# A change to a kernel

A Trainium2 kernel in raw Bass. Each change is traced through the code before it is run; then its result is given, and at the end why.

## The inputs

From the reference program:

~~~python
D_MODEL = 1024
BATCH = 1
SEQ = 1024
DEPTH = 2
GRID_W = 64
CTX_LEN = 256
HEAD_DIM = 64
Q_BLOCK = 128
WINDOW = 128
ROPE_THETA = 10000.0
RMS_EPS = 1e-6
GN_EPS = 64e-5
N_EVEN = (DEPTH + 1) // 2
N_ODD = DEPTH // 2
A_HEADS = D_MODEL // (2 * HEAD_DIM)
A_KV_HEADS = A_HEADS // 4
B_HEADS = D_MODEL // (2 * HEAD_DIM)
B_LORA = 64
A_WIDTH = A_HEADS * HEAD_DIM
A_KV_WIDTH = A_KV_HEADS * HEAD_DIM
B_WIDTH = B_HEADS * HEAD_DIM
B_PROJ = 3 * B_WIDTH + 4 * B_LORA
EVEN_IN = A_WIDTH + 2 * A_KV_WIDTH + B_PROJ + A_WIDTH + B_WIDTH
EVEN_MIX = A_WIDTH + B_WIDTH
C_HEADS = D_MODEL // HEAD_DIM
C_KV_HEADS = C_HEADS // 4
C_WIDTH = C_HEADS * HEAD_DIM
C_KV_WIDTH = C_KV_HEADS * HEAD_DIM
ODD_IN = C_WIDTH + 2 * C_KV_WIDTH + C_WIDTH
kernel_name = 'hybrid_dit_gqa_rwkv7_swa_prefix'
_drawn_inputs = setup_inputs
def setup_inputs(seed: int = 0) -> dict:
    key = jax.random.key(seed)
    ks = jax.random.split(key, 27)
    f32 = jnp.float32
    D = D_MODEL
    def nrm(k, shape, s):
        return jax.random.normal(k, shape, f32) * s
    return {
        'x': nrm(ks[0], (BATCH, SEQ, D), 1.0),
        'c': nrm(ks[1], (BATCH, D), 1.0),
        'ctx': nrm(ks[2], (BATCH, CTX_LEN, D), 1.0),
        'c_ctx': nrm(ks[3], (D,), 1.0),
        'w_mod': nrm(ks[4], (DEPTH, D, 3 * D), 0.5 * D ** -0.5),
        'b_mod': nrm(ks[5], (DEPTH, 3 * D), 0.01),
        'g_pre': 1.0 + nrm(ks[6], (DEPTH, D), 0.05),
        'g_post': 1.0 + nrm(ks[7], (DEPTH, D), 0.05),
        'w_in_even': nrm(ks[8], (N_EVEN, D, EVEN_IN), D ** -0.5),
        'w_out_even': nrm(ks[9], (N_EVEN, EVEN_MIX, D), EVEN_MIX ** -0.5),
        'qn_a': 1.0 + nrm(ks[10], (N_EVEN, HEAD_DIM), 0.05),
        'kn_a': 1.0 + nrm(ks[11], (N_EVEN, HEAD_DIM), 0.05),
        'mu_b': jax.random.uniform(ks[12], (N_EVEN, B_PROJ), f32, 0.1, 0.9),
        'w0_b': nrm(ks[13], (N_EVEN, 2, B_WIDTH), 0.5),
        'w2_b': nrm(ks[14], (N_EVEN, 2, B_LORA, B_WIDTH), B_LORA ** -0.5),
        'a0_b': nrm(ks[15], (N_EVEN, 2, B_WIDTH), 0.5),
        'a2_b': nrm(ks[16], (N_EVEN, 2, B_LORA, B_WIDTH), B_LORA ** -0.5),
        'kk_b': 0.85 + nrm(ks[17], (N_EVEN, B_WIDTH), 0.05),
        'ka_b': 1.0 + nrm(ks[18], (N_EVEN, B_WIDTH), 0.05),
        'rk_b': nrm(ks[19], (N_EVEN, B_HEADS, HEAD_DIM), 0.1),
        'gn_w_b': 1.0 + nrm(ks[20], (N_EVEN, B_WIDTH), 0.05),
        'gn_b_b': nrm(ks[21], (N_EVEN, B_WIDTH), 0.01),
        'w_in_odd': nrm(ks[22], (N_ODD, D, ODD_IN), D ** -0.5),
        'w_out_odd': nrm(ks[23], (N_ODD, C_WIDTH, D), C_WIDTH ** -0.5),
        'qn_c': 1.0 + nrm(ks[24], (N_ODD, HEAD_DIM), 0.05),
        'kn_c': 1.0 + nrm(ks[25], (N_ODD, HEAD_DIM), 0.05),
        'sink_c': nrm(ks[26], (N_ODD, C_HEADS), 0.5),
    }
def setup_inputs(seed=0):
    import zlib
    import numpy as np
    out = dict(_drawn_inputs(seed))
    spreads = {}
    factors = {'g_post': 2.842,
     'qn_a': 8.0,
     'kn_a': 8.0,
     'kk_b': 6.764,
     'ka_b': 2.721,
     'gn_w_b': 4.337,
     'gn_b_b': 8.0,
     'qn_c': 8.0,
     'kn_c': 8.0,
     'sink_c': 8.0}
    for name, (base, spread) in spreads.items():
        noise = np.random.default_rng([zlib.crc32(name.encode()), seed]).standard_normal(out[name].shape)
        drawn = base * np.exp(spread * noise) if base else spread * noise
        out[name] = __import__('jax').numpy.asarray(drawn.astype(out[name].dtype))
    for name, factor in factors.items():
        out[name] = (out[name] * factor).astype(out[name].dtype)
    return out
~~~

## The kernel

This version passes the check below. Parts that the changes do not touch are left out, as marked.

~~~python
from contextlib import ExitStack
import numpy as np
import concourse.bass as bass
from concourse import mybir
F32 = mybir.dt.float32
F32R = mybir.dt.float32r
ALU = mybir.AluOpType
ACT = mybir.ActivationFunctionType
AX = mybir.AxisListType.X
AXS = mybir.AxisListType.XY
P = 128
D = 1024
SEQ = 1024
CTX = 256
TOK = SEQ + CTX
NT = TOK // P
NTX = SEQ // P
NTC = CTX // P
KC = D // P
HD = 64
# ... lines 21 to 26 left out
BW = 512
PAIRS = BW // P
CHUNK = 64
NCH = TOK // CHUNK
BPROJ = 1792
NFC = BPROJ // P
# ... lines 33 to 35 left out
DECAY = float(np.exp(-0.5))
NEG = -1e30
BLK = 256
C_ID = 0
C_ONES = C_ID + P
# ... lines 41 to 70 left out
    even = np.arange(0, P, 2)
# ... lines 72 to 83 left out
class Stage:
    def __init__(self, nc, name):
        self.nc, self.name, self.stack, self.signals = nc, name, ExitStack(), []
    def sb(self, name, shape, dt=F32):
        return self.stack.enter_context(self.nc.sbuf_tensor(f"{self.name}_{name}", shape, dt))
    def ps(self, name, shape):
        return self.stack.enter_context(self.nc.psum_tensor(f"{self.name}_{name}", shape, F32))
    def sem(self, name):
        self.signals.append(self.nc.alloc_semaphore(f"{self.name}_{name}"))
        return self.signals[-1]
    def sems(self, *names):
        return [self.sem(n) for n in names]
# ... lines 96 to 110 left out
def two_slots(eng, n, body):
    def pair(i):
        for s in range(2):
            body(i, s, i * 2 + s)
    if n >= 2:
        loop(eng, n // 2, pair)
    if n % 2:
        body(n // 2, 0, n - 1)
def at(i):
    return bass.ds(i, 1)
def modulation(nc, c, c_ctx, w_mod, b_mod, mod):
    NB = 3 * D // 512
    with Stage(nc, "modulation") as st:
# ... lines 124 to 127 left out
        bias = st.sb("bias", [2, 2, 3 * D])
        res = st.sb("res", [2, 2, 3 * D])
        acc = [st.ps(f"acc{s}", [P, 512]) for s in range(2)]
        loaded, sig, silu, stored = st.sems("loaded", "sig", "silu", "stored")
        w_in, summed, added = (st.sems(f"{n}0", f"{n}1") for n in ("w_in", "summed", "added"))
# ... lines 133 to 135 left out
        with nc.Block() as block:
            @block.sync
            def _(sp):
# ... lines 139 to 144 left out
                def load(i, s, b, l):
                    sp.wait_ge(summed[s], i)
                    sp.dma_start(w[:, s], w_mod[l].rearrange("(k p) n -> p k n", p=P)[:, :, bass.ds(b * 512, 512)]
                                 ).then_inc(w_in[s], 16)
# ... lines 149 to 159 left out
            def _(dve):
# ... lines 161 to 163 left out
                def add(i, s, b, l):
                    dve.wait_ge(summed[s], i + 1)
                    cols = bass.ds(b * 512, 512)
# ... lines 167 to 183 left out
def projected(nc, name, l, src_x, src_ctx, g_pre, mod, w, jobs, gains, consts, mu=None):
# ... lines 185 to 187 left out
    NX, NA, NG = 3, 3, 3
# ... lines 189 to 212 left out
    with Stage(nc, name) as st:
# ... lines 214 to 218 left out
        ident = st.sb("ident", [P, P])
# ... lines 220 to 229 left out
        sq = area[:, NX * D:]
# ... lines 231 to 244 left out
        ms, sw, vt = aux[:, 0], aux[:, 1], aux[:, 2]
# ... lines 246 to 254 left out
        out_stored = st.sems(*(f"out_stored{s}" for s in range(NG)))
        if mu is not None:
# ... lines 257 to 261 left out
            half = st.sb("half", [P, NFC])
            mu_in, mu_done, neared, kept, mixed = st.sems("mu_in", "mu_done", "neared", "kept", "mixed")
# ... lines 264 to 285 left out
        with nc.Block() as block:
            @block.sync
            def _(sp):
                def load_x(t):
                    if t >= NX:
                        sp.wait_ge(scaled, t - NX + 1)
                    src = src_x[t * P:(t + 1) * P] if t < NTX else src_ctx[(t - NTX) * P:(t - NTX + 1) * P]
# ... lines 293 to 325 left out
            def _(act):
                act.wait_ge(readied, 2 if mu is not None else 1)
                def first(t):
# ... lines 329 to 340 left out
                def read(u):
                    _, n = seg(u)
                    src = acc[u % NA][:, 0:n]
# ... lines 344 to 354 left out
                    to = xs[:, xs_rank[u] % 2, 0:n]
# ... lines 356 to 400 left out
            def _(pool):
# ... lines 402 to 405 left out
                def add(t):
# ... lines 407 to 414 left out
                def store_mix(j):
                    m, b = mix_rank[j], jobs[j]["b"]
                    pool.wait_ge(mixed, m + 1)
                    dst = jobs[j]["dst"][b]
# ... lines 419 to 427 left out
                    pool.tensor_tensor(ht[:, k % 2, 0:n], xs[:, xs_rank[u] % 2, 0:n], table[:, job_of(u)["which"], t0:t0 + n],
                                       ALU.mult).then_inc(cosined, 1)
# ... lines 430 to 435 left out
                def store_heads(u):
# ... lines 437 to 439 left out
                    for dst, part, rows_ in job_of(u)["to"](t0, n):
                        src = (hs, ls)[part][rows_, k % 2, 0:n].bitcast(F32)
                        if len(dst.shape) == 3:
                            src = src.rearrange("p (t n) -> p t n", n=P)
# ... lines 444 to 485 left out
            def _(dve):
# ... lines 487 to 490 left out
                def first(t):
# ... lines 492 to 501 left out
                def keep_low(t):
                    part = (slice(None), slice(None), slice(t * P, (t + 1) * P))
                    dve.wait_ge(high, t + 1)
                    dve.tensor_tensor(lo[part], tr[t % 2], hi[part].bitcast(F32), ALU.subtract).then_inc(low, 1)
                def split(j):
                    s = j % 2
                    dve.wait_ge(w_in[s], (j // 2 + 1) * 16)
                    if j >= 2:
                        dve.wait_ge(summed, last_of[j - 2] + 1)
                    dve.tensor_copy(whi[:, s], raw[:, s]).then_inc(w_high, 1)
                    dve.wait_ge(w_high, j + 1)
                    dve.tensor_tensor(wlo[:, s], raw[:, s], whi[:, s].bitcast(F32), ALU.subtract).then_inc(w_low, 1)
                def gate(u):
                    _, n = seg(u)
                    s = out_rank[u] % NG
                    dve.wait_ge(sig, gate_rank[u] + 1)
                    if out_rank[u] >= NG:
                        dve.wait_ge(out_stored[s], out_rank[u] // NG * 16)
                    dve.tensor_tensor(outs[:, s, 0:n], acc[u % NA][:, 0:n], xs[:, xs_rank[u] % 2, 0:n], ALU.mult).then_inc(gated, 1)
                def mix_job(j):
# ... lines 522 to 528 left out
                    dve.scalar_tensor_tensor(mix[:, m % 2], near[:], half[:, b:b + 1], mix[:, m % 2], ALU.mult, ALU.add).then_inc(mixed, 1)
                def refine(u):
# ... lines 531 to 537 left out
                    dve.scalar_tensor_tensor(hz[:, 0, 0:n], ms[:, 0:n], HD * EPS, hz[:, 0, 0:n], ALU.add, ALU.mult).then_inc(halved, 1)
                    dve.wait_ge(halved, k + 1)
                    dve.scalar_tensor_tensor(hr[:, 0, 0:n], hz[:, 0, 0:n], -1.5, hr[:, 0, 0:n], ALU.add, ALU.mult).then_inc(refined, 1)
                def head_low(u):
# ... lines 542 to 546 left out
                    dve.tensor_tensor(ls[:, k % 2, 0:n], ho[:, 0:n], hs[:, k % 2, 0:n].bitcast(F32), ALU.subtract).then_inc(split_lo, 1)
                def norm(u):
# ... lines 549 to 551 left out
                    dve.wait_ge(refined, k + 1)
# ... lines 553 to 563 left out
                first(0)
                split(0)
                first(1)
                split(1)
                if mu is not None:
                    dve.wait_ge(mu_in, 16)
                    dve.tensor_scalar(keep[:], mus[:], -1.0, 1.0, ALU.mult, ALU.add).then_inc(mu_done, 1)
                    dve.tensor_scalar(half[:], mus[:], 0.5, None, ALU.mult).then_inc(mu_done, 1)
                for what, i in order:
                    if what == "T":
                        if i + 2 < NT:
                            first(i + 2)
# ... lines 576 to 591 left out
                    if is_kind(i - 2, "rope"):
                        norm(i - 2)
            @block.tensor
            def _(pe):
                pe.wait_ge(loaded, 128)
                def turn(t):
                    pe.wait_ge(shifted, t + 1)
                    if t >= 2:
                        pe.wait_ge(low, t - 1)
                    for k in range(KC):
                        last = pe.transpose(tr[t % 2][:, k, :], xn[:, t % NX, k * P:(k + 1) * P], ident[:])
                    last.then_inc(turned, 1)
                def product(u):
# ... lines 605 to 607 left out
                    pe.wait_ge(low, min(NT, (t0 + n) // P))
# ... lines 609 to 614 left out
                    split_products(pe, acc[u % NA][:, 0:n], lambda k: whi[:, j % 2, k, :], lambda k: wlo[:, j % 2, k, :],
                                   lambda k: hi[:, k, t0:t0 + n], lambda k: lo[:, k, t0:t0 + n]).then_inc(summed, 1)
                def measure(u):
# ... lines 618 to 621 left out
                    if k >= 1:
                        pe.wait_ge(halved, k)
                    pe.matmul(ms[:, 0:n], block1[:], hsq[:, k % 2, 0:n], start=True, stop=True)
                    pe.matmul(sw[:, 0:n], rot[:, job_of(u)["which"]], xs[:, xs_rank[u] % 2, 0:n], start=True, stop=True).then_inc(measured, 1)
                def turn_back(u):
# ... lines 627 to 629 left out
                    if k >= 1:
                        pe.wait_ge(v_moved, k)
                    for c in range(n // P):
                        last = pe.transpose(vt[:, c * P:(c + 1) * P], xs[:, xs_rank[u] % 2, c * P:(c + 1) * P], ident[:])
                    last.then_inc(v_turned, 1)
                for what, i in order:
                    if what == "T":
                        turn(i)
                        continue
                    if i < NU:
                        product(i)
                    if is_kind(i - 1, "rope"):
                        measure(i - 1)
                    if is_kind(i - 1, "value"):
                        turn_back(i - 1)
def decayed_streams(nc, rkvz, w0, w2, a0, a2, k_k, k_a, r_k, consts, streams, wcs, vtok, bonus):
    SPANS = ((0, 512), (512, 512), (1024, 256))
    with Stage(nc, "decay") as st:
        ones = st.sb("ones", [P, P])
        ident = st.sb("ident", [P, P])
        carry = st.sb("carry", [P, 2, TOK])
        tz = st.sb("tz", [P, TOK])
# ... lines 652 to 849 stand in the diff
    ORDER = ([NTX, NTX + 1] + list(range(NTX)), [NTX + 1, NTX] + list(range(NTX))[::-1])
    with Stage(nc, "scan") as st:
        ident = st.sb("ident", [P, P])
        eye = st.sb("eye", [P, HD])
        gmask = st.sb("gmask", [P, 2, 2, CHUNK])
        lmask = st.sb("lmask", [P, LEVELS + 1, CHUNK])
        state = st.sb("state", [P, 2, 2, 4, HD])
        wend = st.sb("wend", [P, 2, 2, 2, 2, NT])
        L = [st.sb(f"L{s}", [P, 2, 2, 4 * P]) for s in range(2)]
        V = [st.sb(f"V{s}", [P, 2, 2 * P]) for s in range(6)]
        RI = [st.sb(f"RI{s}", [P, NU, P]) for s in range(2)]
        LA = [st.sb(f"LA{s}", [P, NU, 2, HD]) for s in range(2)]
        LB = st.sb("LB", [P, NU, HD])
        DG = st.sb("DG", [P, NU, HD])
        AV = [st.sb(f"AV{s}", [P, NU, P]) for s in range(3)]
        off = [st.sb(f"off{s}", [P, LEVELS, NU, HD]) for s in range(2)]
        X = [st.sb(f"X{s}", [P, NU, HD]) for s in range(2)]
        XT = [st.sb(f"XT{s}", [P, NU, HD]) for s in range(3)]
        Y = [st.sb(f"Y{s}", [P, NU, HD]) for s in range(2)]
        PD = [st.sb(f"PD{s}", [P, NU, P]) for s in range(2)]
        YO = [st.sb(f"YO{s}", [P, 2, 4, HD]) for s in range(2)]
        EQ = [st.sb(f"EQ{s}", [P, NU, P]) for s in range(2)]
        U = [st.sb(f"U{s}", [P, NU, 2, P]) for s in range(4)]
# ... lines 873 to 875 left out
        sums = [st.ps(f"sums{d}", [P, 2, 4, HD]) for d in range(2)]
        ident_in, masks_in, zero_in, wend_in, eyes_in = st.sems("ident_in", "masks_in", "zero_in", "wend_in", "eyes_in")
        (turned, turn_read, gram_in, gram_read, shifted, diagonal, started, off_done, av_in, av_read, x0_in, x0_read,
         p_in, p_read, eq_in, eq_read, z_in, state_new, out_read) = st.sems(
            "turned", "turn_read", "gram_in", "gram_read", "shifted", "diagonal", "started", "off_done", "av_in", "av_read",
            "x0_in", "x0_read", "p_in", "p_read", "eq_in", "eq_read", "z_in", "state_new", "out_read")
        l_in, r_in, stored, y_in, y_read, xy_in, x_less, yx_in, xt_less = (st.sems(f"{n}0", f"{n}1") for n in (
            "l_in", "r_in", "stored", "y_in", "y_read", "xy_in", "x_less", "yx_in", "xt_less"))
        v_in = st.sems(*(f"v_in{s}" for s in range(6)))
        def half_of(c):
            return slice(c * HD, (c + 1) * HD)
        def unit(h, d, g):
# ... lines 888 to 899 left out
        with nc.Block() as block:
            @block.sync
            def _(sp):
                def load_streams(j):
                    s, r = j % 2, j % 2
                    for d in range(2):
                        for g in range(2):
                            sp.dma_start(L[s][:, d, g], streams[d, 2 * r + g, :, tile(j, d)]).then_inc(l_in[s], 16)
                def load_values(j):
                    s, r = j % 6, j % 2
                    for d in range(2):
                        sp.dma_start(V[s][:, d], vtok[tile(j, d) * P:(tile(j, d) + 1) * P, 2 * r * P:2 * (r + 1) * P]
                                     ).then_inc(v_in[s], 16)
                def load_reads(j):
                    s, r = j % 2, j % 2
                    for d in range(2):
                        for g in range(2):
                            for c in range(2):
                                sp.dma_start(
                                    RI[s][half_of(c), unit(0, d, g):NU:4, half_of(c)],
                                    streams[d, 2 * r + g, :, tile(j, d), c * CHUNK:(c + 1) * CHUNK].rearrange(
# ... lines 921 to 927 left out
                sp.dma_start(ident[:], consts[:, C_ID:C_ID + P]).then_inc(ident_in, 16)
                load_streams(0)
                sp.dma_start(gmask[:].rearrange("p a b n -> p (a b n)"), consts[:, C_GRAM:C_GRAM + 4 * CHUNK]).then_inc(masks_in, 16)
                sp.dma_start(lmask[:].rearrange("p a n -> p (a n)"), consts[:, C_HALF:C_HALF + (LEVELS + 1) * CHUNK]
                             ).then_inc(masks_in, 16)
                sp.dma_start(eye[:], consts[:, C_SUM:C_SUM + HD]).then_inc(masks_in, 16)
# ... lines 934 to 936 left out
                for s in range(2):
                    for c in range(2):
                        for h in range(2):
                            for d in range(2):
                                u = unit(h, d, 0)
                                sp.dma_start(RI[s][half_of(c), u:u + 2, half_of(1 - c)],
                                             consts[0:HD, C_ID:C_ID + HD][:, None, :].to_broadcast([HD, 2, HD])).then_inc(eyes_in, 16)
                load_reads(0)
                sp.dma_start(state[:].rearrange("p a b c n -> p (a b c n)"), consts[:, C_ZERO:C_ZERO + 16 * HD]).then_inc(zero_in, 16)
                with nc.allow_non_contiguous_dma(reason="one decay per chunk and feature"):
                    for c in range(2):
                        for d in range(2):
                            for h in range(2):
                                for r in range(2):
                                    for g in range(2):
                                        sp.dma_start(wend[half_of(1 - c), d, r, h, g, :],
                                                     wcs[d][2 * r + g, half_of(h), c]).then_inc(wend_in, 16)
# ... lines 954 to 970 left out
            def _(pool):
                pool.wait_ge(masks_in, 48)
                def masks(j):
                    s = j % 2
                    triangles = LA[s][:, :, 0, :]
                    pool.wait_ge(shifted, j + 1)
# ... lines 977 to 982 left out
                    pool.tensor_tensor(XT[j % 3][:], eye[:, None, :].to_broadcast([P, NU, HD]), DG[:],
                                       ALU.subtract).then_inc(started, 1)
# ... lines 985 to 992 left out
            def _(act):
                def turned_out(j, f):
                    src = gram[:, f % 2].rearrange("p (q h k) -> p h q k", q=4, h=2)
# ... lines 996 to 1000 left out
                    for c in range(2):
                        if f == 0:
                            to = AV[j % 3][half_of(1 - c), :, 0:HD]
                        else:
                            to = U[j % 4][half_of(c), :, f - 1, half_of(1 - c)]
# ... lines 1006 to 1017 left out
                def first(j):
# ... lines 1019 to 1069 left out
            def _(dve):
# ... lines 1071 to 1101 left out
                def read(j, x):
# ... lines 1103 to 1106 left out
                    for d in range(2):
                        half = half_of(1 - (x ^ d))
# ... lines 1109 to 1137 left out
            def _(pe):
# ... lines 1139 to 1155 left out
                def grams(j, d):
# ... lines 1157 to 1161 left out
                    for g in range(2):
                        for b in range(2):
                            for c in range(2):
                                for h in range(2):
                                    x = L[s][half_of(h), d, g].rearrange("p (f n) -> p f n", f=4)
                                    to = (g * 2 + b) * P
# ... lines 1168 to 1170 left out
                def first(j):
# ... lines 1172 to 1225 left out
                def p(j):
                    s = j % 2
                    pe.wait_ge(xt_less[s], climbed(j, LEVELS, LEVELS))
                    for x in range(2):
                        dst = (small, wide)[x][s][:].rearrange("p (u a) n -> p u (a n)", a=2)
# ... lines 1231 to 1235 left out
                def eq_one(j, x, u, c):
                    s = j % 2
                    dst = (small, wide)[x][s][:].rearrange("p (u a) n -> p u (a n)", a=2)
# ... lines 1239 to 1275 left out
                def z(j, x):
# ... lines 1277 to 1284 left out
                    for h in range(2):
                        for g in range(2):
                            for n in range(3):
                                for d in range(2):
                                    u, half = unit(h, d, g), half_of(x ^ d)
                                    for o in range(2):
                                        to, cols = sums[d][half_of(o), x, h * 2 + g, :], half_of(o)
# ... lines 1292 to 1344 left out
def attention(nc, name, qst, kst, vrows, consts, orows, ngroups, units, edge=None, sink=None, prepare=None):
# ... lines 1346 to 1351 left out
    spans = [1 if len(x) < 8 else 2 for x in tiles_of]
# ... lines 1353 to 1367 left out
    with Stage(nc, name) as st:
        ident = st.sb("ident", [P, P])
        ones = st.sb("ones", [P, P])
# ... lines 1371 to 1418 left out
                def load(i):
                    u, s = units[i], i % NSLOT
                    if i >= NSLOT:
                        sp.wait_ge(turned_in, base[i - NSLOT + 1])
                    src = qst[u["tile"], u["group"]]
                    sp.dma_start(Q[:, s].bitcast(F32), src).then_inc(q_in[s], 16)
                    sp.dma_start(QM[0:HD, s].bitcast(F32), src[0:HD]).then_inc(qm_in[s], 16)
# ... lines 1426 to 1643 left out
def closing(nc, name, l, orows, gates, tiles, sides, w_hi, w_lo, consts, g_post, mod, rwkv=None):
# ... lines 1645 to 1647 left out
    NL, NG = 4, 3
    with Stage(nc, name) as st:
        ident = st.sb("ident", [P, P])
# ... lines 1651 to 1663 left out
        (loaded, readied, gained, multiplied, turned, high, low, summed, squared, rooted, inverted, scaled, added) = st.sems(
            "loaded", "readied", "gained", "multiplied", "turned", "high", "low", "summed", "squared", "rooted", "inverted",
            "scaled", "added")
# ... lines 1667 to 1694 left out
                def load(i):
                    t, s = tiles[i], i % NL
                    if i >= NL:
                        sp.wait_ge(turned, i - NL + 1)
                    if rwkv:
                        for d in range(2):
                            sp.dma_start(y[:, s, d * BW:(d + 1) * BW], ydir[d][t * P:(t + 1) * P]).then_inc(y_in[s], 16)
                        sp.dma_start(v[:, s], vtok[t * P:(t + 1) * P]).then_inc(y_in[s], 16)
                        sp.dma_start(bo[:, s], bonus[:, :, t * P:(t + 1) * P].rearrange("q p n -> p q n")).then_inc(y_in[s], 16)
                    sp.dma_start(o[:, s, 0:OW], orows[t * P:(t + 1) * P]).then_inc(o_in[s], 16)
# ... lines 1705 to 1787 left out
                def bonus_of(i):
                    s = i % NL
                    pool.wait_ge(y_in[s], (i // NL + 1) * 64)
                    pool.wait_ge(bon_read, i + 1)
                    pool.tensor_tensor(heads_of(v[:, s], 8), heads_of(v[:, s], 8),
                                       bsum[:, i % 2, :, None].to_broadcast([P, 8, HD]), ALU.mult).then_inc(bonused, 1)
                    pool.wait_ge(bonused, i + 1)
                    pool.tensor_tensor(v[:, s], v[:, s], gb[:], ALU.add).then_inc(v_done, 1)
# ... lines 1796 to 1924 left out
    rkvz = scratch("rkvz", NFC, P, TOK)
    streams = scratch("streams", 2, PAIRS, P, NT, 4 * P)
    wcs, vtok = scratch("wcs", 2, PAIRS, P, 2, NT), scratch("vtok", TOK, BW)
    bonus, ydir = scratch("bonus", PAIRS, P, TOK), scratch("ydir", 2, TOK, BW)
# ... lines 1929 to 1934 left out
    x, ctx, consts = a["x"][0], a["ctx"][0], a["consts"]
# ... lines 1936 to 2011 left out
~~~

## The check

Each version is built for the chip and then run in the instruction-level simulator with its race detector on. The run must end, and the outputs must be finite and agree with the reference within bounds. A version can fail by a data race, a semaphore race, a deadlock, NaN or inf, wrong values, a read of memory that it has not written, or a refusal by the build. The simulator fills memory that was never written with NaN and refuses most reads of bytes that still belong to an earlier tile. The race detector takes semaphore waits and drains, with what follows from them, as order. Queue order serves between TensorE's matmuls and transposes, except in the row-tile case below; on another engine it does not order a compute instruction's write after an earlier compute instruction's read, whatever the distance. It also counts as data races, when nothing orders them, two engines on one PSUM bank and 32-partition quadrant, reads included; two matmuls from different row tiles of one tiling mode into one bank and quadrant; and two Pool instructions in which different Q7 cores both read or both write the same 16 partitions, the cores being counted from each operand's start partition. A wait on an engine's compute instruction covers its earlier compute instructions. Most reads of SBUF or PSUM bytes last written under another tensor's name are refused, padding included.

## Change 1, to the kernel above

~~~diff
--- before.py
+++ after.py
@@ -652,198 +652,248 @@
         za = st.sb("za", [P, TOK])
         w0c = st.sb("w0c", [P, 2, PAIRS])
         a0c = st.sb("a0c", [P, 2, PAIRS])
-        kkc, kac, rkc, kan = (st.sb(n, [P, PAIRS]) for n in ("kkc", "kac", "rkc", "kan"))
+        kkc, kac, rkc, kan, kkn = (st.sb(n, [P, PAIRS]) for n in ("kkc", "kac", "rkc", "kan", "kkn"))
         rkv = st.sb("rkv", [P, 2, 3, TOK])
         w2s = st.sb("w2s", [P, 2, P])
         a2s = st.sb("a2s", [P, 2, P])
         sq = st.sb("sq", [P, TOK])
         norm = st.sb("norm", [P, TOK])
         kk = st.sb("kk", [P, TOK])
-        sig, rate, cum, before, e_in, e_to, e_from = (
-            st.sb(n, [P, TOK]) for n in ("sig", "rate", "cum", "before", "e_in", "e_to", "e_from"))
+        root = st.sb("root", [P, TOK])
+        rate, sig, cum, before, e_in, e_to, e_from = (
+            st.sb(n, [P, TOK]) for n in ("rate", "sig", "cum", "before", "e_in", "e_to", "e_from"))
         b_, km = st.sb("b", [P, TOK]), st.sb("km", [P, 2, TOK])
-        out = st.sb("out", [P, NT, 4 * P])
-        tot = st.sb("tot", [P, 2, NT])
+        out = st.sb("out", [P, 2, NT, 4 * P])
+        tot = st.sb("tot", [P, 2, 2, NT])
         vt = st.sb("vt", [P, NT, P])
         bon = st.sb("bon", [P, TOK])
         even = st.ps("even", [P, 3 * 512])
         odd = st.ps("odd", [P, 3 * 512])
-        loaded, ready, zin, tanhed = st.sems("loaded", "ready", "zin", "tanhed")
+        loaded, ready, prepared, zin, tanhed = st.sems("loaded", "ready", "prepared", "zin", "tanhed")
         rkv_in = st.sems("rkv_in0", "rkv_in1")
+        out_stored, tot_stored = (st.sems(f"{n}0", f"{n}1") for n in ("out_stored", "tot_stored"))
+        (squared, even_in, odd_in, even_read, odd_read, clamped, rooted, halved, newton, refined, unit, summed, shifted, exp_in,
+         exp_to, exp_from, mixed, km_done, b_made, r_done, a_done, k_done, b_done, totals, bon_sum, bon_done, bon_stored,
+         v_stored) = st.sems(
+            "squared", "even_in", "odd_in", "even_read", "odd_read", "clamped", "rooted", "halved", "newton", "refined", "unit",
+            "summed", "shifted", "exp_in", "exp_to", "exp_from", "mixed", "km_done", "b_made", "r_done", "a_done", "k_done",
+            "b_done", "totals", "bon_sum", "bon_done", "bon_stored", "v_stored")
         def by_tile(ap):
             return ap.rearrange("p (t n) -> p t n", n=P)
-        names = ("squared", "even_in", "odd_in", "even_read", "odd_read", "clamped", "inverted", "unit",
-                 "rated", "summed", "shifted", "exp_in", "exp_to", "exp_from", "r_done", "a_done", "mixed", "km_done",
-                 "k_done", "b_made", "b_done", "totals", "out_stored", "bon_sum", "bon_done", "bon_stored",
-                 "sig_used", "v_stored", "tot_stored")
-        S = {n: st.sem(n) for n in names}
         with nc.Block() as block:
             @block.sync
             def _(sp):
-                sp.dma_start(ones[:], consts[:, C_ONES:C_ONES + P]).then_inc(loaded, 16)
-                sp.dma_start(ident[:], consts[:, C_ID:C_ID + P]).then_inc(loaded, 16)
-                sp.dma_start(tz[:], rkvz[12]).then_inc(zin, 16)
-                sp.dma_start(za[:], rkvz[13]).then_inc(loaded, 16)
+                def load(b):
+                    s, cols = b % 2, slice(b * P, (b + 1) * P)
+                    if b >= 2:
+                        sp.wait_ge(bon_done, b - 1)
+                    sp.dma_start(rkv[:, s, 1], rkvz[b + PAIRS]).then_inc(rkv_in[s], 16)
+                    sp.dma_start(w2s[:, s], w2.rearrange("d r n -> (d r) n")[:, cols]).then_inc(rkv_in[s], 16)
+                    sp.dma_start(a2s[:, s], a2.rearrange("d r n -> (d r) n")[:, cols]).then_inc(rkv_in[s], 16)
+                    for n in (0, 2):
+                        sp.dma_start(rkv[:, s, n], rkvz[b + n * PAIRS]).then_inc(rkv_in[s], 16)
                 with nc.allow_non_contiguous_dma(reason="columns of 512 values"):
+                    for dst, src in ((kkc, k_k), (kac, k_a), (rkc, r_k)):
+                        sp.dma_start(dst[:], src.rearrange("(c p) -> p c", p=P)).then_inc(loaded, 16)
                     for d in range(2):
                         sp.dma_start(w0c[:, d], w0[d].rearrange("(c p) -> p c", p=P)).then_inc(loaded, 16)
                         sp.dma_start(a0c[:, d], a0[d].rearrange("(c p) -> p c", p=P)).then_inc(loaded, 16)
-                    for dst, src in ((kkc, k_k), (kac, k_a), (rkc, r_k)):
-                        sp.dma_start(dst[:], src.rearrange("(c p) -> p c", p=P)).then_inc(loaded, 16)
-                def load(i, s, b):
-                    sp.wait_ge(S["bon_done"], i * 2)
-                    cols = bass.ds(b * P, P)
-                    sp.dma_start(w2s[:, s], w2.rearrange("d r n -> (d r) n")[:, cols]).then_inc(rkv_in[s], 16)
-                    sp.dma_start(a2s[:, s], a2.rearrange("d r n -> (d r) n")[:, cols]).then_inc(rkv_in[s], 16)
-                    for n in range(3):
-                        sp.dma_start(rkv[:, s, n], rkvz[at(b + n * PAIRS)].rearrange("a p n -> (a p) n")
-                                     ).then_inc(rkv_in[s], 16)
-                two_slots(sp, PAIRS, load)
+                sp.dma_start(ones[:], consts[:, C_ONES:C_ONES + P]).then_inc(loaded, 16)
+                sp.dma_start(tz[:], rkvz[12]).then_inc(zin, 16)
+                sp.dma_start(za[:], rkvz[13]).then_inc(loaded, 16)
+                sp.dma_start(ident[:], consts[:, C_ID:C_ID + P]).then_inc(loaded, 16)
+                for b in range(PAIRS):
+                    load(b)
             @block.scalar
             def _(act):
+                def norm_of(b):
+                    s = b % 2
+                    act.wait_ge(rkv_in[s], b // 2 * 80 + 80)
+                    if b >= 1:
+                        act.wait_ge(refined, b)
+                    act.activation(sq[:], rkv[:, s, 1], ACT.Square, scale=kkc[:, b:b + 1]).then_inc(squared, 1)
+                    act.wait_ge(clamped, b + 1)
+                    if b >= 1:
+                        act.wait_ge(unit, b)
+                    act.activation(root[:], norm[:], ACT.Abs_reciprocal_sqrt).then_inc(rooted, 1)
+                    act.wait_ge(rooted, b + 1)
+                    act.activation(sq[:], root[:], ACT.Square, scale=0.5 ** 0.5).then_inc(halved, 1)
+                def gates_of(b, d):
+                    n = 2 * b + d
+                    act.wait_ge(odd_in, b * 3 + d + 1)
+                    if n >= 1:
+                        act.wait_ge(shifted, n)
+                    act.activation(rate[:], odd[:, 0:TOK], ACT.Sigmoid, bias=w0c[:, d, b:b + 1]).then_inc(odd_read, 1)
+                    act.wait_ge(even_in, b * 3 + d + 2)
+                    if n >= 1:
+                        act.wait_ge(b_made, n)
+                    act.activation(sig[:], even[:, 0:TOK], ACT.Sigmoid, bias=a0c[:, d, b:b + 1]).then_inc(even_read, 1)
+                def exponentials(b, d):
+                    n = 2 * b + d
+                    act.wait_ge(summed, n + 1)
+                    if n >= 1:
+                        act.wait_ge(r_done, n)
+                    act.activation(e_to[:], cum[:], ACT.Exp, scale=-DECAY).then_inc(exp_to, 1)
+                    if n >= 1:
+                        act.wait_ge(b_done, n)
+                    act.activation(e_from[:], cum[:], ACT.Exp, scale=DECAY).then_inc(exp_from, 1)
+                    act.wait_ge(shifted, n + 1)
+                    if n >= 1:
+                        act.wait_ge(a_done, n)
+                    act.activation(e_in[:], before[:], ACT.Exp, scale=-DECAY).then_inc(exp_in, 1)
+                    act.wait_ge(exp_to, n + 1)
+                    if n >= 2:
+                        act.wait_ge(tot_stored[d], b * 16)
+                    first = CHUNK - 1 if d == 0 else 0
+                    act.activation(tot[:, d].rearrange("p c t -> p t c"), e_to[:, first::CHUNK].rearrange("p (t c) -> p t c", c=2),
+                                   ACT.Copy).then_inc(totals, 1)
+                    act.wait_ge(totals, n + 1)
+                    act.dma_start(wcs[d][b], tot[:, d]).then_inc(tot_stored[d], 16)
                 act.wait_ge(zin, 16)
                 act.activation(tz[:], tz[:], ACT.Tanh).then_inc(tanhed, 1)
-                act.wait_ge(ready, 4)
-                def step(i, s, b):
-                    act.wait_ge(rkv_in[s], i * 80 + 80)
-                    act.wait_ge(S["even_in"], b * 3)
-                    act.activation(sq[:], rkv[:, s, 1], ACT.Square, scale=kkc[:, at(b)]).then_inc(S["squared"], 1)
-                    act.wait_ge(S["even_in"], b * 3 + 1)
-                    act.wait_ge(S["unit"], b)
-                    act.activation(norm[:], even[:, 0:TOK], ACT.Sqrt).then_inc(S["even_read"], 1)
-                    for d in range(2):
-                        n = b * 2 + d
-                        act.wait_ge(S["odd_in"], b * 3 + d + 1)
-                        act.wait_ge(S["b_made"], n)
-                        act.activation(rate[:], odd[:, 0:TOK], ACT.Sigmoid, bias=w0c[:, d, at(b)]).then_inc(S["odd_read"], 1)
-                        act.wait_ge(S["even_in"], b * 3 + d + 2)
-                        act.wait_ge(S["mixed"], n)
-                        act.activation(sig[:], even[:, 0:TOK], ACT.Sigmoid, bias=a0c[:, d, at(b)]).then_inc(S["even_read"], 1)
-                        act.wait_ge(S["summed"], n + 1)
-                        act.wait_ge(S["r_done"], n)
-                        act.activation(e_to[:], cum[:], ACT.Exp).then_inc(S["exp_to"], 1)
-                        act.wait_ge(S["b_done"], n)
-                        act.activation(e_from[:], cum[:], ACT.Exp, scale=-1.0).then_inc(S["exp_from"], 1)
-                        act.wait_ge(S["shifted"], n + 1)
-                        act.wait_ge(S["a_done"], n)
-                        act.activation(e_in[:], before[:], ACT.Exp).then_inc(S["exp_in"], 1)
-                        act.wait_ge(S["exp_to"], n + 1)
-                        act.wait_ge(S["tot_stored"], n * 16)
-                        first = CHUNK - 1 if d == 0 else 0
-                        act.activation(tot[:].rearrange("p c t -> p t c"), e_to[:, first::CHUNK].rearrange("p (t c) -> p t c", c=2),
-                                       ACT.Copy).then_inc(S["totals"], 1)
-                        act.wait_ge(S["totals"], n + 1)
-                        act.dma_start(wcs[d][at(b)].rearrange("a p c t -> (a p) c t"), tot[:]).then_inc(S["tot_stored"], 16)
-                    act.wait_ge(S["odd_in"], b * 3 + 3)
-                    act.wait_ge(S["v_stored"], b * 16)
-                    act.activation(vt[:].rearrange("p t n -> p (t n)"), odd[:, 0:TOK], ACT.Copy).then_inc(S["odd_read"], 1)
-                    act.wait_ge(S["odd_read"], b * 3 + 3)
-                    act.dma_start(vtok.rearrange("(t p) n -> p t n", p=P)[:, :, bass.ds(b * P, P)], vt[:]
-                                  ).then_inc(S["v_stored"], 16)
-                two_slots(act, PAIRS, step)
-                act.wait_ge(S["v_stored"], PAIRS * 16)
-                act.wait_ge(S["tot_stored"], PAIRS * 32)
+                act.wait_ge(loaded, 160)
+                norm_of(0)
+                for b in range(PAIRS):
+                    gates_of(b, 0)
+                    exponentials(b, 0)
+                    gates_of(b, 1)
+                    exponentials(b, 1)
+                    act.wait_ge(odd_in, b * 3 + 3)
+                    if b >= 1:
+                        act.wait_ge(v_stored, b * 16)
+                    act.activation(vt[:].rearrange("p t n -> p (t n)"), odd[:, 0:TOK], ACT.Copy).then_inc(odd_read, 1)
+                    act.wait_ge(odd_read, b * 3 + 3)
+                    act.dma_start(vtok.rearrange("(t p) n -> p t n", p=P)[:, :, b * P:(b + 1) * P], vt[:]).then_inc(v_stored, 16)
+                    if b + 1 < PAIRS:
+                        norm_of(b + 1)
+                act.wait_ge(v_stored, PAIRS * 16)
+                for d in range(2):
+                    act.wait_ge(tot_stored[d], PAIRS * 16)
             @block.gpsimd
             def _(pool):
                 pool.memset(carry[:], 1.0).then_inc(ready, 1)
+                pool.wait_ge(ready, 1)
+                pool.memset(carry[:, 0, ::CHUNK], 0.0).then_inc(ready, 1)
                 pool.wait_ge(ready, 2)
-                pool.memset(carry[:, 0, ::CHUNK], 0.0).then_inc(ready, 1)
                 pool.memset(carry[:, 1, CHUNK - 1::CHUNK], 0.0).then_inc(ready, 1)
-                def step(i, s, b):
+                for b in range(PAIRS):
                     for d in range(2):
-                        n = b * 2 + d
-                        pool.wait_ge(rkv_in[s], i * 80 + 80)
-                        pool.wait_ge(S["exp_to"], n + 1)
-                        pool.wait_ge(S["out_stored"], n * 16)
-                        pool.tensor_tensor(out[:, :, 0:P], by_tile(rkv[:, s, 0]), by_tile(e_to[:]), ALU.mult).then_inc(S["r_done"], 1)
-                        pool.wait_ge(S["r_done"], n + 1)
-                        pool.wait_ge(S["a_done"], n + 1)
-                        pool.wait_ge(S["k_done"], n + 1)
-                        pool.wait_ge(S["b_done"], n + 1)
-                        pool.dma_start(streams[d][at(b)].rearrange("a p t n -> (a p) t n"), out[:]
-                                       ).then_inc(S["out_stored"], 16)
-                    pool.wait_ge(S["bon_done"], b + 1)
-                    pool.dma_start(bonus[at(b)].rearrange("a p n -> (a p) n"), bon[:]).then_inc(S["bon_stored"], 16)
-                two_slots(pool, PAIRS, step)
-                pool.wait_ge(S["out_stored"], PAIRS * 32)
-                pool.wait_ge(S["bon_stored"], PAIRS * 16)
+                        n = 2 * b + d
+                        pool.wait_ge(r_done, n + 1)
+                        pool.wait_ge(a_done, n + 1)
+                        pool.wait_ge(k_done, n + 1)
+                        pool.wait_ge(b_done, n + 1)
+                        pool.dma_start(streams[d][b], out[:, d]).then_inc(out_stored[d], 16)
+                    pool.wait_ge(bon_done, b + 1)
+                    pool.dma_start(bonus[b], bon[:]).then_inc(bon_stored, 16)
+                for d in range(2):
+                    pool.wait_ge(out_stored[d], PAIRS * 16)
+                pool.wait_ge(bon_stored, PAIRS * 16)
             @block.vector
             def _(dve):
-                dve.wait_ge(loaded, 16 * 10)
-                dve.tensor_scalar(kan[:], kac[:], -1.0, 1.0, ALU.mult, ALU.add).then_inc(ready, 1)
-                dve.wait_ge(ready, 4)
-                def step(i, s, b):
-                    k = rkv[:, s, 1]
-                    dve.wait_ge(rkv_in[s], i * 80 + 80)
-                    dve.wait_ge(S["even_read"], b * 3 + 1)
-                    dve.tensor_scalar(norm[:], norm[:], 1e-12, None, ALU.max).then_inc(S["clamped"], 1)
-                    dve.wait_ge(S["clamped"], b + 1)
-                    dve.reciprocal(norm[:], norm[:]).then_inc(S["inverted"], 1)
-                    dve.wait_ge(S["inverted"], b + 1)
-                    dve.scalar_tensor_tensor(kk[:], k, kkc[:, at(b)], norm[:], ALU.mult, ALU.mult).then_inc(S["unit"], 1)
-                    for d in range(2):
-                        n = b * 2 + d
-                        back = slice(None, None, 1 if d == 0 else -1)
-                        dve.wait_ge(S["odd_read"], b * 3 + d + 1)
-                        dve.tensor_scalar(rate[:], rate[:], -DECAY, None, ALU.mult).then_inc(S["rated"], 1)
-                        dve.wait_ge(S["rated"], n + 1)
-                        dve.wait_ge(S["exp_from"], n)
-                        dve.tensor_tensor_scan(cum[:, back], carry[:, d, back], rate[:, back], 0.0,
-                                               ALU.mult, ALU.add).then_inc(S["summed"], 1)
-                        dve.wait_ge(S["summed"], n + 1)
-                        dve.wait_ge(S["exp_in"], n)
-                        dve.tensor_tensor(before[:], cum[:], rate[:], ALU.subtract).then_inc(S["shifted"], 1)
-                        dve.wait_ge(S["even_read"], b * 3 + d + 2)
-                        if d == 0:
-                            dve.wait_ge(S["bon_sum"], b)
-                        dve.tensor_scalar(km[:, d], sig[:], kac[:, at(b)], kan[:, at(b)],
-                                          ALU.mult, ALU.add).then_inc(S["mixed"], 1)
-                        dve.wait_ge(S["mixed"], n + 1)
-                        dve.wait_ge(S["unit"], b + 1)
-                        dve.tensor_tensor(b_[:], kk[:], sig[:], ALU.mult).then_inc(S["b_made"], 1)
-                        dve.tensor_tensor(km[:, d], km[:, d], k, ALU.mult).then_inc(S["km_done"], 1)
-                        dve.wait_ge(S["exp_in"], n + 1)
-                        dve.wait_ge(S["out_stored"], n * 16)
-                        dve.tensor_tensor(out[:, :, P:2 * P], by_tile(kk[:]), by_tile(e_in[:]), ALU.mult).then_inc(S["a_done"], 1)
-                        dve.wait_ge(S["km_done"], n + 1)
-                        dve.wait_ge(S["exp_from"], n + 1)
-                        dve.tensor_tensor(out[:, :, 3 * P:4 * P], by_tile(km[:, d]), by_tile(e_from[:]), ALU.mult).then_inc(S["k_done"], 1)
-                        dve.wait_ge(S["b_made"], n + 1)
-                        last = dve.tensor_tensor(out[:, :, 2 * P:3 * P], by_tile(b_[:]), by_tile(e_from[:]), ALU.mult)
-                        last.then_inc(S["b_done"], 1)
-                    dve.wait_ge(S["bon_stored"], b * 16)
-                    dve.wait_ge(S["km_done"], b * 2 + 2)
-                    dve.tensor_tensor(bon[:], km[:, 0], km[:, 1], ALU.add).then_inc(S["bon_sum"], 1)
-                    dve.wait_ge(S["bon_sum"], b + 1)
-                    dve.wait_ge(S["r_done"], b * 2 + 2)
-                    dve.wait_ge(S["odd_in"], b * 3 + 3)
-                    dve.scalar_tensor_tensor(bon[:], rkv[:, s, 0], rkc[:, at(b)], bon[:], ALU.mult, ALU.mult
-                                             ).then_inc(S["bon_done"], 1)
-                two_slots(dve, PAIRS, step)
+                def clamp(b):
+                    dve.wait_ge(even_in, b * 3 + 1)
+                    if b >= 1:
+                        dve.wait_ge(newton, b)
+                    dve.tensor_scalar(norm[:], even[:, 0:TOK], 1e-24, None, ALU.max).then_inc(clamped, 1)
+                def unit_keys(b):
+                    dve.wait_ge(halved, b + 1)
+                    dve.tensor_tensor(norm[:], norm[:], sq[:], ALU.mult).then_inc(newton, 1)
+                    dve.wait_ge(newton, b + 1)
+                    dve.scalar_tensor_tensor(sq[:], norm[:], -1.5, root[:], ALU.add, ALU.mult).then_inc(refined, 1)
+                    dve.wait_ge(refined, b + 1)
+                    dve.scalar_tensor_tensor(kk[:], rkv[:, b % 2, 1], kkn[:, b:b + 1], sq[:], ALU.mult, ALU.mult).then_inc(unit, 1)
+                def sums(b, d):
+                    n = 2 * b + d
+                    back = slice(None, None, 1 if d == 0 else -1)
+                    dve.wait_ge(odd_read, b * 3 + d + 1)
+                    if n >= 1:
+                        dve.wait_ge(exp_from, n)
+                    dve.tensor_tensor_scan(cum[:, back], carry[:, d, back], rate[:, back], 0.0, ALU.mult, ALU.add).then_inc(summed, 1)
+                    dve.wait_ge(summed, n + 1)
+                    if n >= 1:
+                        dve.wait_ge(exp_in, n)
+                    dve.tensor_tensor(before[:], cum[:], rate[:], ALU.subtract).then_inc(shifted, 1)
+                def products(b, d):
+                    n, s, to = 2 * b + d, b % 2, out[:, d]
+                    dve.wait_ge(even_read, 2 * b + d + 1)
+                    dve.wait_ge(unit, b + 1)
+                    dve.tensor_tensor(b_[:], kk[:], sig[:], ALU.mult).then_inc(b_made, 1)
+                    if d == 0 and b >= 1:
+                        dve.wait_ge(bon_sum, b)
+                    dve.tensor_scalar(km[:, d], sig[:], kac[:, b:b + 1], kan[:, b:b + 1], ALU.mult, ALU.add).then_inc(mixed, 1)
+                    dve.wait_ge(mixed, n + 1)
+                    dve.tensor_tensor(km[:, d], km[:, d], rkv[:, s, 1], ALU.mult).then_inc(km_done, 1)
+                    if b >= 1:
+                        dve.wait_ge(out_stored[d], b * 16)
+                    dve.wait_ge(exp_to, n + 1)
+                    dve.tensor_tensor(to[:, :, 0:P], by_tile(rkv[:, s, 0]), by_tile(e_to[:]), ALU.mult).then_inc(r_done, 1)
+                    dve.wait_ge(exp_from, n + 1)
+                    dve.wait_ge(b_made, n + 1)
+                    dve.tensor_tensor(to[:, :, 2 * P:3 * P], by_tile(b_[:]), by_tile(e_from[:]), ALU.mult).then_inc(b_done, 1)
+                    dve.wait_ge(km_done, n + 1)
+                    dve.tensor_tensor(to[:, :, 3 * P:4 * P], by_tile(km[:, d]), by_tile(e_from[:]), ALU.mult).then_inc(k_done, 1)
+                    dve.wait_ge(exp_in, n + 1)
+                    dve.tensor_tensor(to[:, :, P:2 * P], by_tile(kk[:]), by_tile(e_in[:]), ALU.mult).then_inc(a_done, 1)
+                def bonus_of(b):
+                    if b >= 1:
+                        dve.wait_ge(bon_stored, b * 16)
+                    dve.tensor_tensor(bon[:], km[:, 0], km[:, 1], ALU.add).then_inc(bon_sum, 1)
+                    dve.wait_ge(bon_sum, b + 1)
+                    dve.wait_ge(odd_in, b * 3 + 3)
+                    dve.scalar_tensor_tensor(bon[:], rkv[:, b % 2, 0], rkc[:, b:b + 1], bon[:], ALU.mult, ALU.mult).then_inc(bon_done, 1)
+                dve.wait_ge(loaded, 160)
+                dve.tensor_scalar(kan[:], kac[:], -1.0, 1.0, ALU.mult, ALU.add).then_inc(prepared, 1)
+                dve.tensor_scalar(kkn[:], kkc[:], -1.0, None, ALU.mult).then_inc(prepared, 1)
+                dve.wait_ge(prepared, 2)
+                dve.wait_ge(ready, 3)
+                clamp(0)
+                sums(0, 0)
+                unit_keys(0)
+                for b in range(PAIRS):
+                    products(b, 0)
+                    sums(b, 1)
+                    products(b, 1)
+                    if b + 1 < PAIRS:
+                        clamp(b + 1)
+                    bonus_of(b)
+                    if b + 1 < PAIRS:
+                        sums(b + 1, 0)
+                        unit_keys(b + 1)
             @block.tensor
             def _(pe):
-                pe.wait_ge(loaded, 16 * 10)
-                pe.wait_ge(tanhed, 1)
+                pe.wait_ge(loaded, 160)
                 def spans(out_, lhs, rhs):
                     for t0, n in SPANS:
                         last = pe.matmul(out_[:, t0:t0 + n], lhs, rhs[:, t0:t0 + n], start=True, stop=True)
                     return last
-                def step(i, s, b):
-                    pe.wait_ge(S["squared"], b + 1)
-                    pe.wait_ge(S["even_read"], b * 3)
-                    spans(even, ones[:], sq).then_inc(S["even_in"], 1)
-                    pe.wait_ge(rkv_in[s], i * 80 + 80)
+                def squares(b):
+                    pe.wait_ge(squared, b + 1)
+                    if b >= 1:
+                        pe.wait_ge(even_read, b * 2)
+                    spans(even, ones[:], sq).then_inc(even_in, 1)
+                def loras(b, d):
+                    half, s = slice(d * HD, (d + 1) * HD), b % 2
+                    pe.wait_ge(rkv_in[s], b // 2 * 80 + 80)
+                    if b >= 1 or d >= 1:
+                        pe.wait_ge(odd_read, b * 3 + d)
+                    spans(odd, w2s[half, s], tz[half]).then_inc(odd_in, 1)
+                    if d == 0:
+                        pe.wait_ge(clamped, b + 1)
+                    else:
+                        pe.wait_ge(even_read, b * 2 + 1)
+                    spans(even, a2s[half, s], za[half]).then_inc(even_in, 1)
+                pe.wait_ge(tanhed, 1)
+                squares(0)
+                for b in range(PAIRS):
                     for d in range(2):
-                        half = slice(d * HD, (d + 1) * HD)
-                        pe.wait_ge(S["odd_read"], b * 3 + d)
-                        spans(odd, w2s[half, s], tz[half]).then_inc(S["odd_in"], 1)
-                        pe.wait_ge(S["even_read"], b * 3 + d + 1)
-                        spans(even, a2s[half, s], za[half]).then_inc(S["even_in"], 1)
-                    pe.wait_ge(S["odd_read"], b * 3 + 2)
+                        loras(b, d)
+                    pe.wait_ge(odd_read, b * 3 + 2)
                     for t in range(NT):
-                        last = pe.transpose(odd[:, t * P:(t + 1) * P], rkv[:, s, 2, t * P:(t + 1) * P], ident[:])
-                    last.then_inc(S["odd_in"], 1)
-                two_slots(pe, PAIRS, step)
+                        last = pe.transpose(odd[:, t * P:(t + 1) * P], rkv[:, b % 2, 2, t * P:(t + 1) * P], ident[:])
+                    last.then_inc(odd_in, 1)
+                    if b + 1 < PAIRS:
+                        squares(b + 1)
 def chunked_scan(nc, streams, wcs, vtok, consts, ydir):
     NU = 8
     NG = NT * 2
~~~

### Trace

1. The diff in order.
 - Allocations: adds `kkn`, `root` (5120 B), doubles `out` (40960 B) and `tot` by direction. `even` and `odd` stay three banks each.
 - Semaphores: `prepared`, `rooted`, `halved`, `newton`, `refined` are new; `out_stored` and `tot_stored` become per-direction pairs.
 - sync: order of loads; `load(b)` unrolled over four pairs.
 - scalar: `norm_of`, `gates_of`, `exponentials`; the scale -DECAY moves into the Exp; the Sqrt becomes `Abs_reciprocal_sqrt`.
 - gpsimd: only memsets and DMAs remain; the r product moves to the Vector engine.
 - vector: `clamp`, `unit_keys`, `sums`, `products`, `bonus_of`, in a new order.
 - tensor: `squares` and `loras`, with `squares(b + 1)` at the end of a trip.

2. Space. Adding up the printed tensors: ones, ident and carry 11264; tz, za 10240; small columns 144; rkv 30720; w2s, a2s 2048; sq, norm, kk, root 20480; seven streams 35840; b 5120; km 10240; out 40960; tot 160; vt, bon 10240. The total is 177456 B, far below about 208 KiB. PSUM uses six of eight banks.

3. Counts for the loads. `loaded` gets 3 + 4 + ones + za + ident = 10 DMAs, 160, as waited. `rkv_in[s]` gets five DMAs, 80 per load; waits are `b // 2 * 80 + 80`, so 80, 80, 160, 160. `load(2)` waits `bon_done` 1. `bonus_of(0)` waits `odd_in` 3, which covers all PE reads of rkv, w2s and a2s, and earlier Vector reads are covered by `bon_done`. ScalarE's Square of pair 0 precedes `halved`, which the Vector engine awaited. The reuse is ordered.

4. Does the Vector engine read rkv without a wait on `rkv_in`? `unit_keys` waits `halved`, which ScalarE posts after its own `rkv_in` wait, so the order follows.

5. Pool memsets: `ready` goes 1, 2, 3 with a wait before each later memset, and the Vector engine waits 3. `kan` and `kkn` have `prepared` 2. Both closed.

6. PSUM counts. `even_in` per pair: squares 3b+1, loras 3b+2 and 3b+3. `clamp(b)` waits 3b+1; `gates_of` waits 3b+d+2. Writes of `even`: `squares(b)` waits `even_read` 2b, `loras(b,0)` waits `clamped` b+1, `loras(b,1)` waits `even_read` 2b+1. `odd_read` runs 3 per pair, and PE's waits on it are 3b, 3b+1, 3b+2. No two engines meet in one bank unordered.

7. Arithmetic. With s in norm and r in root, newton gives s·r²/2, refined gives (that − 1.5)·r, and `kkn` = −`kkc` restores the sign. The floor 1e-24 on s matches 1e-12 on its root. Dropping -DECAY from rate and putting it into the Exp scales is linear through the scan: e_to uses -DECAY, e_from +DECAY. Values agree.

8. Is sq overwritten early? Before its first write of sq, `norm_of(b)` waits on the Vector engine only for `refined` b, while `unit` of pair b−1 reads sq afterwards. For b = 1, however, ScalarE has passed `gates_of(0,1)`, which waits `b_made` 1; that product follows unit(0) on the Vector engine. Covered.

9. norm: `clamp(b)` waits `newton` b, but refined of pair b−1 reads norm later. The Vector engine itself waited `refined` before `unit`, so that read is over.

10. e_from: the new order is `b_done` first, then the k product, which also reads e_from. ScalarE's rewrite waits `b_done` n, which misses the k product of n−1. Yet `exponentials` first waits `summed` n+1, and the scan of n follows all of products n−1 on the Vector engine. Covered.

11. sig: the same inversion happens here. `products` issues `dve.tensor_tensor(b_[:], kk[:], sig[:], ALU.mult).then_inc(b_made, 1)` and afterwards `dve.tensor_scalar(km[:, d], sig[:], kac[:, b:b + 1], ...).then_inc(mixed, 1)`. Both read sig. ScalarE rewrites it behind `act.wait_ge(b_made, n)`. The removed version waited `S["mixed"], n` for sig. Does another wait cover `mixed`?

12. Case n = 1, `gates_of(0,1)`. ScalarE's waits up to the sig write are `clamped` 1, `summed` 1, `shifted` 1, `odd_in` 2, `even_in` 3, `b_made` 1, plus its own `rooted`, `exp_to` and `totals`.
 - The Vector order is clamp(0), sums(0,0), unit_keys(0), products(0,0). `clamped`, `summed` and `shifted` of value 1 all come before products.
 - `b_made` 1 is the first product and covers only earlier instructions; `mixed` is the next one.
 - `even_in` 3 comes from `loras(0,1)`, whose waits are `rkv_in`, `odd_read` 1 and `even_read` 1, all without the Vector engine's products.
 Nothing orders the read of sig by the km instruction before ScalarE's second Sigmoid write.

13. Timing of that pair. `b_made` 1 releases ScalarE while the Vector engine starts the 1280-element km pass; for b = 0 no `bon_sum` wait stands between. The Trainium skill's overview says engines run in parallel unless a semaphore joins them, so overlap is real when the matmuls are already done.

14. Case n = 2, `gates_of(1,0)`: `norm_of(1)` waited `clamped` 2, and clamp(1) follows products(0,1), so the km read of n = 1 is covered. The case n = 3 repeats step 12 with `b_made` 3 and `shifted` 3 (from sums(1,0)), again uncovered. So the gap recurs at every d = 1, four times.

15. Remaining rewrites. kk: unit(1) follows the wait on `bon_sum` 1, later than the a product. cum: the scan of n follows `exp_in` n, which needed `shifted` n. out: `out_stored[d]` b·16 per half. tot and vt: own stored semaphores. e_to: `r_done` plus the `totals` wait. Closed.

16. Deadlock: clamp(0) needs squares(0); sums(0,0) needs gates_of(0,0); unit_keys(0) needs `halved`; bonus_of(0) needs `odd_in` 3, released by `odd_read` 2. clamp(1) comes after exponentials(0,1), on which norm_of(1) does not depend backwards. No cycle.

17. Weighing: space, counts, values and progress hold. The one fault is the write of sig against the km read on the Vector engine, unordered from the first pair on in every schedule, and the race detector goes by semaphore order. The forecast is a data race on sig between ScalarE and VectorE at n = 1.

Verdict before the run: it fails with a data race (chance of passing: 4 in 100).

### Result

The version failed with a data race.

~~~text
RaceCondition: Single-core race (core 0)
WRITE(decay_sig) without proper synchronization with prior op READ(decay_sig) which is DVE instruction #245, but this WRITE is only synchronized with DVE instructions through #244.
Prior Instruction I-4694 : DVE TensorScalarPtr out=[dt.float32@decay_km_set:[[2560, 128], [1, 1280]]] in=[dt.float32@decay_sig_set:[[1280, 128], [1, 1280]], dt.float32@decay_kac_set:[[4, 128], [1, 1]], dt.float32@decay_kan_set:[[4, 128], [1, 1]]] op0=AluOpType.mult reverse0=False op1=AluOpType.add reverse1=False apply_transpose=False is_tensor_scalar_addr=False is_scalar_tensor_tensor=False is_tensor_tensor_scan=False negate_second_output=False  update:S[decay_mixed]++1
Current Instruction I-4441 : ACT Activation wait:S[decay_b_made]>=1 out=[dt.float32@decay_sig_set:[[1280, 128], [1, 1280]]] in=[dt.float32@decay_even_set:[[1536, 128], [1, 1280]], dt.float32@decay_a0c_set+4:[[8, 128], [1, 1]], 1, 0] func=ActivationFunctionType.Sigmoid  update:S[decay_even_read]++1
~~~

## Trying a fix

Step 12 found this fault: DVE #245 (I-4694) is the km `tensor_scalar` reading `sig` and posting `mixed`. I-4441 is the second Sigmoid, whose `decay_b_made` >= 1 reaches only #244. The rewrite must wait for `mixed`, which the change dropped and which also covers the `b_` product.

~~~diff
--- before.py
+++ after.py
@@ -727,5 +727,5 @@
                     act.wait_ge(even_in, b * 3 + d + 2)
                     if n >= 1:
-                        act.wait_ge(b_made, n)
+                        act.wait_ge(mixed, n)
                     act.activation(sig[:], even[:, 0:TOK], ACT.Sigmoid, bias=a0c[:, d, b:b + 1]).then_inc(even_read, 1)
                 def exponentials(b, d):
~~~

`mixed` n is posted by the last Vector reader of `sig` in step n-1 and covers the earlier `b_made` product, so every rewrite is ordered. It depends on no later Sigmoid: `products(b, 0)` has already passed `even_read` and any `bon_sum` wait, so no cycle appears. Space and counts are unchanged. `e_from` stays ordered through `summed`, and `sq` through the same `mixed` wait. The remaining risk is a hidden fault or the new root's accuracy. Chance of passing: 92 in 100.

The patched version passed the check.

The pass bears out that waiting for `mixed` closes the race and that no other fault lay behind it in the simulator; the patched version was not run on a chip. The patch cures the fault. It gives up only the overlap of the second direction's Sigmoid with the first direction's km `tensor_scalar`, which was the race itself. The rest of the change stands, and the printed code shows no other place to mend.

## Why change 1 failed

When several Vector instructions read a buffer, the rewrite on another engine has to be ordered after the last of them, by a wait on that one or by something that follows it, since of the Vector engine's own instructions a wait on one covers that one and the earlier ones alone. The rule comes from the check's account of semaphore order.

In the passing kernel `S["mixed"], n` protected the km read, and the `S["b_made"], n` wait before `rate` protected the later `b_` read.

On a chip the hazard is real, since the Trainium skill's architecture overview has the engines running in parallel unless a semaphore joins them; whether the Sigmoid overtakes the km pass there is not run.

The trace in hindsight. Steps 11 and 12 decided it: the reversed readers of `sig`, then the list of ScalarE's waits at n = 1. That list leaves out the waits on `zin`, `loaded` and `rkv_in`, which only loads post, so its conclusion holds. Step 14's account stands on the code: n = 2 is covered by `clamped` 2, and n = 1, 3, 5, 7 are open; the message shows only n = 1.

Step 16 is false where it says of exponentials(0,1) "on which norm_of(1) does not depend backwards": norm_of(1) stands after exponentials(0,1) in ScalarE's stream and follows them. There is still no cycle, because of the Vector engine's work exponentials(0,1) needs only products(0,0) and sums(0,1), both ahead of clamp(1).

The pass of the patched version settles the doubts on space, counts and values for the simulator. Only step 2 leaned on left-out lines: it sums this stage alone, and the part of `Stage` that releases the memory of earlier stages is not printed.

To carry over. When a change reorders several readers of one buffer on an engine, check that the writer on the other engine waits on the semaphore of the reader now issued last, on that of a compute instruction issued after it, or on something else that is ordered after that reader. Test each loop trip separately, since another wait may cover some trips and not others.
